# A change to a kernel

A Trainium2 kernel in raw Bass. Each change is traced through the code before it is run; then its result is given, and at the end why.

## The inputs

From the reference program:

~~~python
D_MODEL = 1024
BATCH = 1
SEQ = 1024
DEPTH = 1
DEC_BATCH = 8
DEC_SEQ = 4
PAST_LEN = 2048
PAGE_SIZE = 128
RW_HEADS = 8
RW_HEAD_DIM = 64
RW_WIDTH = RW_HEADS * RW_HEAD_DIM
DECAY_LORA = 64
A_LORA = 64
GATE_LORA = 128
RW_PROJ = 3 * RW_WIDTH + DECAY_LORA + A_LORA + GATE_LORA
RW_SPLITS = (RW_WIDTH, 2 * RW_WIDTH, 3 * RW_WIDTH, 3 * RW_WIDTH + DECAY_LORA, 3 * RW_WIDTH + DECAY_LORA + A_LORA)
LNX_EPS = 64e-5
MLA_HEADS = 8
QK_NOPE = 64
QK_ROPE = 32
V_DIM = 64
Q_LORA = 384
KV_LORA = 256
MLA_WIDTH = MLA_HEADS * V_DIM
MLA_PROJ = Q_LORA + KV_LORA + QK_ROPE
MLA_SCALE = (QK_NOPE + QK_ROPE) ** -0.5
ROPE_THETA = 10000.0
Q_BLOCK = 128
IN_PROJ = MLA_PROJ + RW_PROJ
MIX_WIDTH = RW_WIDTH + MLA_WIDTH
N_MEM = 256
MEM_HEADS = 4
MEM_HEAD_DIM = D_MODEL // MEM_HEADS
MEM_SCALE = MEM_HEAD_DIM ** -0.5
D_FF = 2816
CONV_W = 3
NORM_EPS = 1e-6
kernel_name = 'hymba_rwkv7_mla_memory_convffn_step'
~~~

The reference program's inputs, by name, type and shape:

~~~text
x_prompt: float32 [1, 1024, 1024]
x_sample: float32 [8, 4, 1024]
cache_mla_latent: float32 [1, 160, 128, 256]
cache_mla_krope: float32 [1, 160, 128, 32]
cache_mem_k: float32 [1, 8, 256, 4, 256]
cache_mem_v: float32 [1, 8, 256, 4, 256]
state_rwkv: float32 [1, 8, 8, 64, 64]
state_rwkv_shift: float32 [1, 8, 1792]
state_ffn_conv: float32 [1, 8, 2, 5632]
page_table: int32 [8, 16]
mem_prompt: float32 [1, 256, 1024]
g_mix: float32 [1, 1024]
w_in: float32 [1, 1024, 2464]
q_norm_g: float32 [1, 384]
kv_norm_g: float32 [1, 256]
w_uq: float32 [1, 384, 768]
w_ukv: float32 [1, 256, 1024]
g_mla_out: float32 [1, 512]
rw_mu: float32 [1, 1792]
rw_w0: float32 [1, 512]
rw_w2: float32 [1, 64, 512]
rw_a0: float32 [1, 512]
rw_a2: float32 [1, 64, 512]
rw_g2: float32 [1, 128, 512]
rw_k_k: float32 [1, 512]
rw_k_a: float32 [1, 512]
rw_r_k: float32 [1, 8, 64]
rw_lnx_g: float32 [1, 512]
rw_lnx_b: float32 [1, 512]
w_o: float32 [1, 1024, 1024]
g_mem_q: float32 [1, 1024]
g_mem_kv: float32 [1, 1024]
w_mq: float32 [1, 1024, 1024]
w_mk: float32 [1, 1024, 1024]
w_mv: float32 [1, 1024, 1024]
w_mo: float32 [1, 1024, 1024]
g_ffn: float32 [1, 1024]
w_up: float32 [1, 1024, 5632]
conv_w: float32 [1, 3, 5632]
conv_b: float32 [1, 5632]
w_down: float32 [1, 2816, 1024]
g_final: float32 [1024]
~~~

## The kernel

This version passes the check below. Parts that the changes do not touch are left out, as marked.

~~~python
from contextlib import ExitStack
import numpy as np
import concourse.bass as bass
from concourse import mybir
F32 = mybir.dt.float32
FR = mybir.dt.float32r
I32 = mybir.dt.int32
ALU = mybir.AluOpType
ACT = mybir.ActivationFunctionType
AX = mybir.AxisListType.X
P = 128
D = 1024
TP, NB, TSEQ = 1024, 8, 4
# ... lines 14 to 17 left out
NH, HD = 8, 64
# ... lines 19 to 24 left out
CH = 64
NCH = TP // CH
# ... lines 27 to 29 left out
NM, MH, MD = 256, 4, 256
# ... lines 31 to 46 left out
MK = {}
# ... lines 48 to 106 left out
        self.psum = ctx.enter_context(nc.psum_tensor("psum", [P, 8 * 512], F32))
        self.bank = [self.psum[:, i * 512:(i + 1) * 512] for i in range(8)]
    def sb(self, ctx, name, shape, dt=F32):
        return ctx.enter_context(self.nc.sbuf_tensor(name, shape, dt))
    def at(self, base, name, shape, dt=F32, words=0):
        return self.nc.alloc_sbuf_tensor_at(name, shape, dt, offset=base + 4 * words)
# ... lines 113 to 137 left out
        self.k, self.S = k, {x: k.sem(f"{name}_{x}") for x in ("sums", "root", "inv")}
# ... lines 139 to 152 left out
class TokenScale:
    W = C3 // 4
    def __init__(self, k, name, ctx):
        self.k, self.S = k, {x: k.sem(f"{name}_{x}") for x in ("sums", "root", "inv", "wide", "copied")}
# ... lines 157 to 162 left out
    def widen(self, pe, n, bank):
        W = self.W
# ... lines 165 to 170 left out
    def act(self, act):
        act.wait_ge(self.S["sums"], 1)
        act.activation(self.col[0:self.W, :], self.k.bank[7][0:self.W, 0:T // self.W], ACT.Sqrt,
                       bias=self.k.mask("eps", 1, self.W), scale=1.0 / D).then_inc(self.S["root"], 1)
# ... lines 175 to 177 left out
    def dve(self, dve):
        dve.wait_ge(self.S["root"], 1)
        dve.reciprocal(self.col[0:self.W, :], self.col[0:self.W, :]).then_inc(self.S["inv"], 1)
class NextInput:
    def __init__(self, k, name, gain, H, L, sq):
        self.k, self.gain, self.H, self.L, self.sq = k, gain, H, L, sq
        self.S = {x: k.sem(f"{name}_{x}") for x in ("high", "squared", "low", "added")}
# ... lines 185 to 191 left out
    def dve(self, dve, m):
        x = self.k.x[:, bass.ds(m, 1), :]
        dve.wait_ge(self.S["high"], m + 1)
        dve.scalar_tensor_tensor(self.L[:, bass.ds(m, 1), :], x, self.k.vecs[:, bass.ds(VEC[self.gain] + m, 1)],
                                 self.H[:, bass.ds(m, 1), :].bitcast(F32), ALU.mult, ALU.subtract).then_inc(self.S["low"], 1)
# ... lines 197 to 204 left out
def linear_stage(k, name, w, ep, H, L, slot, part, rows=None, nxt=None, then=()):
# ... lines 206 to 208 left out
    with ExitStack() as ctx:
        norm = TokenScale(k, rows, ctx) if rows else None
        with nc.Block() as block:
# ... lines 212 to 257 left out
            def _(dve):
                def rest(m):
                    dve.wait_ge(w_high, m)
                    dve.tensor_tensor(part[:, m % 2, 1], slot[:, m % 2], part[:, m % 2, 0].bitcast(F32), ALU.subtract).then_inc(w_low, 1)
# ... lines 262 to 282 left out
def proj_stage(k, H, L, x, wide, wv_at, mpw_at):
# ... lines 284 to 286 left out
    S = {n: k.sem(f"pj_{n}") for n in (
        "masks", "vecs", "rot", "sh_in", "w_high", "w_low", "high", "squared", "added", "low", "x_sums", "x_root", "x_inv",
        "made", "taken", "n_sq", "n_added", "n_sums", "n_root", "n_inv", "n_done", "rope", "last", "diff", "first", "shifted", "zero")}
# ... lines 290 to 302 left out
    with ExitStack() as ctx:
# ... lines 304 to 306 left out
        with nc.Block() as block:
# ... lines 308 to 431 left out
            def _(dve):
# ... lines 433 to 436 left out
                def prepare(n, i):
                    dve.wait_ge(S["high"], DK * n + i + 1)
                    dve.wait_ge(S["squared"], DK * n + i + 1)
                    dve.scalar_tensor_tensor(third(L[:, i, :], n), third(x[:, i, :], n), k.vec("g_mix", i),
                                             third(H[:, i, :], n).bitcast(F32), ALU.mult, ALU.subtract).then_inc(S["low"], 1)
# ... lines 442 to 446 left out
                def inverse(n):
                    dve.wait_ge(S["x_root"], n + 1)
                    dve.reciprocal(third(k.acc, n), third(k.acc, n)).then_inc(S["x_inv"], 1)
                    dve.wait_ge(S["x_inv"], n + 1)
# ... lines 451 to 486 left out
                def shift(i):
# ... lines 488 to 491 left out
                    dve.tensor_tensor(t[:, :, 1:T], p[:, :, 0:T - 1], p[:, :, 1:T], ALU.subtract).then_inc(S["diff"], 1)
                    dve.tensor_scalar(t[:, :, 0:1], p[:, :, 0:1], -1.0, None, ALU.mult)
                    dve.wait_ge(S["diff"], i + 1)
                    dve.tensor_tensor(t[:, :, TP:T:TSEQ], sh0[:, one, :], p[:, :, TP:T:TSEQ], ALU.subtract).then_inc(S["first"], 1)
# ... lines 496 to 537 left out
def mla_prompt_stage(k, free_y, cq_low, qabs, qrope):
    nc, io = k.nc, k.io
    S = {n: k.sem(f"mp_{n}") for n in (
        "cq_high", "cq_low", "w_high", "w_low", "q_made", "k_made", "v_made", "ukt_made", "qabs_made", "q_taken", "qr_cos", "qr_sin", "qr_taken",
        "k_taken", "v_taken", "masks", "ukt_taken", "qabs_taken", "s_made", "maxed", "m_ready", "e_done", "r_done",
        "t_made", "t_taken", "o_made", "o_taken", "ot_made", "ot_taken", "kr_there", "out")}
# ... lines 544 to 547 left out
    with ExitStack() as ctx:
# ... lines 549 to 564 left out
        with nc.Block() as block:
            @block.sync
            def _(sp):
                def load(h, j):
                    sp.dma_start(uq[:, j], io["w_uq"][bass.ds(h, 1)].rearrange("a p n -> p (a n)")).then_inc(w_in[j], 16)
                    sp.dma_start(ukv[:, j].rearrange("p k n -> p (k n)"),
                                 io["w_ukv"][bass.ds(h, 1)].rearrange("a p n -> p (a n)")).then_inc(w_in[j], 16)
# ... lines 572 to 582 left out
            def _(pool):
                def divide(i, j, free=True):
# ... lines 585 to 591 left out
                    pool.tensor_tensor(uqp[:, j, 1], uq[:, j], uqp[:, j, 0].bitcast(F32), ALU.subtract).then_inc(S["w_low"], 1)
# ... lines 593 to 598 left out
            def _(pe):
# ... lines 600 to 672 left out
                def values(h, i):
                    pe.wait_ge(S["t_taken"], NG * h + GSUM[i] + 2)
                    pe.wait_ge(S["o_taken"], TILES * h + i + 1)
# ... lines 676 to 678 left out
                    mm.then_inc(S["o_made"], 1)
                def outputs(h, g):
                    pe.wait_ge(S["o_taken"], TILES * h + 4 * g + 5)
# ... lines 682 to 777 left out
            def _(dve):
                for n in range(3):
                    for i in range(QK):
                        dve.wait_ge(S["cq_high"], QK * n + i + 1)
                        dve.tensor_tensor(third(cq_low[:, i, :], n), third(cq[:, i, :], n), third(cq_high[:, i, :], n).bitcast(F32),
                                          ALU.subtract).then_inc(S["cq_low"], 1)
                dve.sem_inc(S["o_taken"], 1)
# ... lines 785 to 818 left out
                def head(it, j, follows=True):
                    h = 2 * it + j
                    for i in range(TILES):
# ... lines 822 to 829 left out
                        dve.wait_ge(S["o_made"], TILES * h + i + 1)
                        dve.wait_ge(S["r_done"], TILES * h + i + 1)
                        dve.tensor_scalar(ot[:, i, j * HD:(j + 1) * HD], B[6][:, 0:HD], rinv[:, i:i + 1], None, ALU.mult)\
                           .then_inc(S["o_taken"], 1)
# ... lines 834 to 847 left out
def mla_sample_stage(k, free_y, free_cq, qabs, qrope, gates):
    nc, io = k.nc, k.io
    R = NH * TSEQ
    GP, GC, NQ, NSLOT = 4, 4 * PAGE, NPG // 4, 3
    S = {n: k.sem(f"ms_{n}") for n in (
        "pg", "w", "gates", "kr0", "qd_zero", "qd", "stack", "big", "minus", "new_made", "nsc", "nmax", "nk",
        "tr_made", "tr_taken", "t_made", "t_taken", "u_taken", "s_made", "gm", "rm", "dm", "b_made", "m_ready", "e_done", "l_sum", "l_diag",
        "pn_made", "pn_taken", "pt_made", "pt_taken", "o_made", "o_taken", "ot_made", "r_done", "ot_taken", "uv_made")}
# ... lines 856 to 863 left out
    ident, ones = k.mask("ident"), k.mask("ones")
    rw, X = k.rw, {n: k.sem(f"sh_{n}") for n in ("diff", "first")}
    with ExitStack() as ctx:
# ... lines 867 to 899 left out
        def load_keys(eng, e):
            eng.wait_ge(S["pg"], 16)
            for b in range(NB):
                if b >= NSLOT:
                    eng.wait_ge(S["o_made"], b - NSLOT + 1)
                for n in LOADED[e]:
                    load_page(eng, e, b, b % NSLOT, n)
        with nc.Block() as block:
# ... lines 908 to 921 left out
            def _(pe):
# ... lines 923 to 945 left out
                def rope_keys(b, n):
# ... lines 947 to 951 left out
                    pe.transpose(xb[:, n * P:(n + 1) * P],
                                 kr[:, b % NSLOT, GP * n:GP * (n + 1), :].rearrange("p a c -> p (a c)"), ident).then_inc(S["tr_made"], 1)
# ... lines 954 to 976 left out
                def probabilities(b):
# ... lines 978 to 980 left out
                    pe.transpose(pn_ps, sc[:, j, GC:], ident).then_inc(S["pn_made"], 1)
# ... lines 982 to 984 left out
                def outputs(b):
# ... lines 986 to 992 left out
                    pe.matmul(o_ps, pnT[:, :], new[:, :], start=False, stop=True, skip_group_check=True).then_inc(S["o_made"], 1)
                def turn_outputs(b):
                    pe.wait_ge(S["l_diag"], b + 1)
                    pe.wait_ge(S["o_taken"], b + 1)
# ... lines 997 to 1042 left out
            def _(act):
# ... lines 1044 to 1070 left out
                for b in range(NB):
                    for n in range(NQ):
# ... lines 1073 to 1078 left out
                        if n and b < NB - 1:
                            if n == 1 and b + 1 >= NSLOT:
                                act.wait_ge(S["o_made"], b + 2 - NSLOT)
# ... lines 1082 to 1085 left out
            def _(dve):
                dve.memset(qd[:, :, :, :], 0.0).then_inc(S["qd_zero"], 1)
                dve.memset(nsc[:, :], NEG).then_inc(S["minus"], 1)
                dve.reduce_sum(stack[:, :], ident.rearrange("p (g r) -> p r g", g=GP), AX).then_inc(S["stack"], 1)
# ... lines 1090 to 1103 left out
                dve.tensor_tensor(tmp[:, :, 1:T], p[:, :, 0:T - 1], p[:, :, 1:T], ALU.subtract).then_inc(X["diff"], 1)
                dve.tensor_scalar(tmp[:, :, 0:1], p[:, :, 0:1], -1.0, None, ALU.mult)
                dve.wait_ge(X["diff"], 1)
                dve.tensor_tensor(tmp[:, :, TP:T:TSEQ], k.sh0[:, m:RWK, :], p[:, :, TP:T:TSEQ], ALU.subtract).then_inc(X["first"], 1)
                dve.wait_ge(X["first"], 1)
                dve.scalar_tensor_tensor(p[:, :, 0:T], tmp[:, :, 0:T], k.vec("rw_mu", m), p[:, :, 0:T], ALU.mult, ALU.add)
                def maximum(b):
# ... lines 1111 to 1115 left out
                    dve.tensor_scalar(dm[:, :], ident, stat[:, 1:2], -SCALE, ALU.mult, ALU.mult).then_inc(S["dm"], 1)
# ... lines 1117 to 1131 left out
                def take_outputs(b):
                    dve.wait_ge(S["o_made"], b + 1)
                    dve.tensor_copy(ol[:, :], o_ps).then_inc(S["o_taken"], 1)
# ... lines 1135 to 1162 left out
def rwkv_prep_stage(k, c, a, kk, keep, tail, w2):
    nc, io, rw = k.nc, k.io, k.rw
    B = k.bank
    S = {n: k.sem(f"rp_{n}") for n in (
        "keep", "own", "zero", "half", "tanh", "z_made", "z_taken", "a_made", "a_taken", "kk", "sq", "ss_made",
        "root", "inv", "bc_made", "bc_taken", "m_squared", "m_sums", "m_added", "m_root", "m_inv", "m_wide", "m_row")}
# ... lines 1169 to 1173 left out
    G, NT = 4, (T + P - 1) // P
# ... lines 1175 to 1178 left out
    with ExitStack() as ctx:
# ... lines 1180 to 1196 left out
        with nc.Block() as block:
# ... lines 1198 to 1224 left out
            def _(pe):
                ident, ones, ends = k.mask("ident"), k.mask("ones", 1), k.mask("pick", 2)
                def gates(q):
                    for n in range(3):
# ... lines 1229 to 1233 left out
                        if i >= 2:
                            pe.wait_ge(S["a_taken"], i - 1)
                        pe.matmul(B[2 + i % 2][:, 0:C3], w2[64:128, q * P:(q + 1) * P], third(rw[64:128, 12, 0:T], n),
                                  start=True, stop=True).then_inc(S["a_made"], 1)
# ... lines 1238 to 1254 left out
                def key_scales(q):
                    if q == 0:
                        pe.wait_ge(S["inv"], 2)
                        pe.wait_ge(S["z_taken"], 3 * G)
                        pe.wait_ge(S["a_taken"], 3 * G)
# ... lines 1260 to 1336 left out
            def _(act):
                def gates(q):
                    for n in range(3):
# ... lines 1340 to 1343 left out
                        act.wait_ge(S["a_made"], i + 1)
                        act.activation(a[:, q, n * C3:(n + 1) * C3], B[2 + i % 2][:, 0:C3], ACT.Tanh,
                                       bias=hb[:, G + q:G + q + 1], scale=0.5).then_inc(S["a_taken"], 1)
# ... lines 1347 to 1417 left out
            def _(dve):
# ... lines 1419 to 1424 left out
                def memory_low(i):
                    dve.wait_ge(M["high"], i + 1)
                    dve.scalar_tensor_tensor(low[:, i, :], mem[:, i, :], k.vec("g_mem_kv", i), high[:, i, :].bitcast(F32),
                                             ALU.mult, ALU.subtract).then_inc(M["low"], 1)
                def rest(s):
                    dve.wait_ge(M["w_high"], s + 1)
                    dve.tensor_tensor(part[:, s % NP, 1], slot[:, s % 2], part[:, s % NP, 0].bitcast(F32), ALU.subtract)\
# ... lines 1432 to 1460 left out
                def keys_scaled(q):
# ... lines 1462 to 1467 left out
                    if q == 0:
                        dve.wait_ge(S["a_taken"], 3 * G)
                    own(dve.tensor_scalar(t[:, :], aq, 1.0, hb[:, 2 * G + q:2 * G + q + 1], ALU.subtract, ALU.mult))
# ... lines 1471 to 1508 left out
                rest(9)
                rest(10)
                keys_scaled(1)
                rest(11)
                rest(12)
                keys_scaled(2)
                mla_added()
                rest(13)
                mla_inverse()
                rest(14)
                keys_scaled(3)
                rest(15)
# ... lines 1521 to 1538 stand in the diff
        ex_ = k.sb(ctx, "rc_exp", [P, 2, 3, 4, CH])
        end = k.sb(ctx, "rc_end", [P, 4, 1])
        prev = k.sb(ctx, "rc_prev", [P, 4, CH])
        KR_ = k.sb(ctx, "rc_KR", [P, 2, 4, 2, CH])
        BK_ = k.sb(ctx, "rc_BK", [P, 2, 4, 3, CH])
        A4_ = k.sb(ctx, "rc_A4", [P, 2, 4, 4, CH])
        W_ = k.sb(ctx, "rc_W", [P, 2, 4, 3, CH])
        tm_ = k.sb(ctx, "rc_tm", [P, 2, 4, 4, CH])
        MV_t = k.sb(ctx, "rc_MV", [P, 2, 4, CH])
        WT_t = k.sb(ctx, "rc_WT", [P, 2, 4, CH])
        SA, St, S1 = [k.at(tail, f"rc_{n}", [P, 4, CH], words=4 * CH * i) for i, n in enumerate(("SA", "S", "S1"))]
        mla_high, mla_low = k.mla_high, k.mla_low
        assert nc.sbuf_base <= mh_at
        pairs = lambda hf: (2 * hf, 2 * hf + 1)
        def pe_products(pe, c_):
# ... lines 1554 to 1577 stand in the diff
                i = 2 * c_ + hf + 1
                pe.wait_ge(S["l_taken"], i)
                pe.wait_ge(S["a_taken"], i)
                pe.wait_ge(S["vt_taken"], i)
                for q, p in enumerate(pairs(hf)):
                    if levels > 2:
                        for h in HALF:
                            pe.matmul(PY[hf][h, at(128 * q)], W[h, p, N_, :], A4[h, p, 0, :], start=True, stop=True)
                    for h in HALF:
                        pe.matmul(PY[hf][h, at(128 * q + 64)], A4[h, p, 0, :], W[h, p, N_, :], start=True, stop=True)
                    for h in HALF:
                        mm = pe.matmul(PY[hf][h, at(MV_ + 64 * q)], A4[h, p, 2, :], tm[h, p, 2, :], start=True, stop=True)
                mm.then_inc(S["lev_made"], 1)
        def pe_levels(pe, c_, levels):
            W, tm = W_[:, c_ % 2], tm_[:, c_ % 2]
            for lev in range(1, levels):
                for hf in range(2):
                    if lev == 1:
                        pe.wait_ge(S["mv_taken"], 2 * c_ + hf + 1)
                    pe.wait_ge(S["n_taken"], 10 * c_ + 2 * (lev - 1) + hf + 1)
                    pe.wait_ge(S["t_taken"], 12 * c_ + 2 * (lev - 1) + hf + 1)
                    for q, p in enumerate(pairs(hf)):
                        for h in HALF:
                            mm = pe.matmul(PV[hf][h, at(64 * q)], W[h, p, N_, :], W[h, p, TT_, :], start=True, stop=True)
                        if lev < levels - 2:
                            for h in HALF:
                                pe.matmul(PY[hf][h, at(128 * q)], W[h, p, N_, :], W[h, p, NT_, :], start=True, stop=True)
                        if lev < levels - 1:
                            for h in HALF:
                                mm = pe.matmul(PY[hf][h, at(128 * q + 64)], W[h, p, NT_, :], W[h, p, N_, :], start=True, stop=True)
                    mm.then_inc(S["lev_made"], 1)
# ... lines 1609 to 1616 stand in the diff
            if n == 0:
                if not isinstance(c_, int) or c_ >= 2:
                    act.wait_ge(S["bd"], 5 * (c_ - 1))
                act.activation(ex_[:, sl, 0], c[:, :, tok], ACT.Exp, scale=DECAY).then_inc(S["exp"], 1)
            elif n == 1:
                act.activation(ex_[:, sl, 1], c[:, :, tok], ACT.Exp, scale=-DECAY).then_inc(S["exp"], 1)
            else:
                act.wait_ge(S["prev"], c_ + 1)
                act.activation(ex_[:, sl, 2], prev[:, :, :], ACT.Exp, scale=DECAY).then_inc(S["exp"], 1)
        def act_common(act, c_, sl, ahead=True, levels=LEVELS):
            W, tm, MV, WT = W_[:, sl], tm_[:, sl], MV_t[:, sl], WT_t[:, sl]
            for hf in range(2):
                pp = slice(2 * hf, 2 * hf + 2)
                act.wait_ge(S["vt_made"], 2 * c_ + hf + 1)
                act.activation(tm[:, pp, :, :].rearrange("p q a n -> p (q a n)"), PY[hf], ACT.Copy).then_inc(S["vt_taken"], 1)
# ... lines 1632 to 1634 left out
            for lev in range(levels - 1):
                for hf in range(2):
                    pp = slice(2 * hf, 2 * hf + 2)
                    act.wait_ge(S["lev_made"], 12 * c_ + 2 * lev + hf + 1)
                    if lev < levels - 2:
                        act.activation(W[:, pp, 0:2, :].rearrange("p q a n -> p q (a n)"), two(PY[hf], 0, 128), ACT.Copy)\
                           .then_inc(S["n_taken"], 1)
                    else:
                        act.activation(W[:, pp, N_, :], two(PY[hf], 0, 128)[:, :, CH:], ACT.Copy).then_inc(S["n_taken"], 1)
                    if lev == 0:
                        act.activation(MV[:, pp, :], two(PY[hf], MV_), ACT.Copy).then_inc(S["mv_taken"], 1)
                if ahead and lev == 0:
                    exponential(act, c_ + 1, 1 - sl, 2)
            if ahead:
                act.wait_ge(S["s_ready"], 4 * (c_ + 1))
                act.activation(end[:, :, :], c[:, :, bass.ds(c_ * CH + CH, 1)], ACT.Exp, scale=DECAY).then_inc(S["end"], 1)
            for hf in range(2):
                pp = slice(2 * hf, 2 * hf + 2)
                act.wait_ge(S["wt_made"], 2 * c_ + hf + 1)
                act.activation(WT[:, pp, :], two(PY[hf], WT_), ACT.Copy).then_inc(S["wt_taken"], 1)
        def decay_before(dve, c_):
            tok = bass.ds(c_ * CH, CH)
            dve.tensor_tensor(prev[:, :, :], c[:, :, tok], keep[:, tok].unsqueeze(1).broadcast_to([P, 4, CH]), ALU.mult)\
               .then_inc(S["prev"], 1)
        def scaled(dve, c_, sl, n):
            tok = bass.ds(c_ * CH, CH)
            KR, BK, ex = KR_[:, sl], BK_[:, sl], ex_[:, sl]
            if n == 0:
                ins = dve.tensor_copy(BK[:, :, 2, :], rw[:, 8:12, tok])
            elif n == 1:
                dve.wait_ge(S["exp"], 3 * c_ + 1)
                ins = dve.tensor_tensor(KR[:, :, 1, :], rw[:, 0:4, tok], ex[:, 0], ALU.mult)
            elif n == 2:
                dve.wait_ge(S["exp"], 3 * c_ + 2)
                ins = dve.scalar_tensor_tensor(BK[:, :, 0, :], b[:, :, tok], 0.5, ex[:, 1], ALU.mult, ALU.mult)
            elif n == 3:
                ins = dve.tensor_tensor(BK[:, :, 1, :], rw[:, 4:8, tok], ex[:, 1], ALU.mult)
            else:
                dve.wait_ge(S["exp"], 3 * c_ + 3)
                ins = dve.tensor_tensor(KR[:, :, 0, :], kk[:, :, tok], ex[:, 2], ALU.mult)
            ins.then_inc(S["bd"], 1)
        def dve_masks(dve, c_, sl, g):
            W, A4 = W_[:, sl], A4_[:, sl]
            for hf in range(2):
                i, pp = 2 * c_ + hf + 1, slice(2 * hf, 2 * hf + 2)
                dve.wait_ge(S["a_made"], i)
                dve.tensor_tensor(W[:, pp, N_, :], two(PV[hf], L_RAW), rm[:, g, 0, :].unsqueeze(1).broadcast_to([P, 2, CH]),
                                  ALU.mult).then_inc(S["l_taken"], 1)
                dve.tensor_tensor(A4[:, pp, :, :].rearrange("p q (j a) n -> p (q j) (a n)", j=2),
                                  PX[hf].rearrange("p (q n) -> p q n", q=4),
                                  rm[:, g, 1:3, :].rearrange("p a n -> p (a n)").unsqueeze(1).broadcast_to([P, 4, P]), ALU.mult)\
                   .then_inc(S["a_taken"], 1)
                dve.wait_ge(S["a_taken"], i)
                dve.scalar_tensor_tensor(W[:, pp, TT_, :], A4[:, pp, 0, :], -1.0,
                                         rm[:, g, 3, :].unsqueeze(1).broadcast_to([P, 2, CH]), ALU.mult, ALU.add)\
                   .then_inc(S["t_taken"], 1)
        def dve_levels(dve, c_, sl, ahead=True, levels=LEVELS):
            W = W_[:, sl]
            for lev in range(1, levels):
                for hf in range(2):
                    pp = slice(2 * hf, 2 * hf + 2)
                    dve.wait_ge(S["lev_made"], 12 * c_ + 2 * lev + hf + 1)
                    dve.wait_ge(S["t_taken"], 12 * c_ + 2 * (lev - 1) + hf + 1)
                    dve.tensor_tensor(W[:, pp, TT_, :], W[:, pp, TT_, :], two(PV[hf], 0), ALU.add)\
                       .then_inc(S["t_taken"], 1)
                if ahead and lev <= 4:
                    scaled(dve, c_ + 1, 1 - sl, lev - 1)
# ... lines 1702 to 1710 stand in the diff
                dve.wait_ge(S["o_made"], 2 * c_ + hf + 1)
# ... lines 1712 to 1718 stand in the diff
                sp.dma_start(rm[:, :, :, :].rearrange("p a b n -> p (a b n)"), io["rwmasks"]).then_inc(S["masks"], 16)
                sp.wait_ge(S["s_ready"], 4 * (NCH + 1))
                for j, h in enumerate(HALF):
                    sp.dma_start(io["o_rwkv_p"].rearrange("(q j) k v -> j k q v", j=2)[j], St[h, :, :]).then_inc(S["out"], 16)
                sp.wait_ge(S["out"], 32)
                sp.wait_ge(k.mem_out, 32)
            @block.gpsimd
            def _(pool):
                pool.memset(St[:, :, :], 0.0).then_inc(S["zero"], 1)
                own = Chain(pool, S["m_own"])
                for c_ in range(NCH):
                    i, n = c_ // 4, c_ % 4 * (T // 4)
                    col = slice(n, n + T // 4)
                    pool.wait_ge(S["s_ready"], 4 * max(c_ + 1, 2))
                    x, high = k.mla[:, i, col], mla_high[:, i, col]
                    own(pool.tensor_tensor(x, x, k.acc[:, col], ALU.mult))
                    own(pool.tensor_tensor(x, x, k.vec("g_mla_out", i).broadcast_to([P, T // 4]), ALU.mult))
                    own(pool.tensor_tensor(high, x, k.mask("ones", 1).broadcast_to([P, T // 4]), ALU.mult))
                    own(pool.tensor_tensor(mla_low[:, i, col], x, high.bitcast(F32), ALU.subtract))
            @block.tensor
            def _(pe):
                def solution(c_):
# ... lines 1741 to 1771 stand in the diff
                    if c_:
                        solution(c_ - 1)
                    pe_first_level(pe, c_, LEVELS)
                    if c_:
                        outputs(c_ - 1)
                    pe_levels(pe, c_, LEVELS)
                solution(NCH - 1)
                outputs(NCH - 1)
            @block.scalar
            def _(act):
                def old_state(c_):
                    act.wait_ge(S["s_ready"], 4 * (c_ + 1))
                    act.wait_ge(S["end"], c_ + 1)
                    for p in range(4):
                        act.activation(S1[:, p, :], St[:, p, :], ACT.Copy, scale=end[:, p, :]).then_inc(S["s1"], 1)
# ... lines 1787 to 1789 left out
                with act.Fori(0, NCH // 2 - 1) as i:
# ... lines 1791 to 1793 left out
                old_state(NCH - 2)
                act_common(act, NCH - 1, 1)
                old_state(NCH - 1)
            @block.vector
            def _(dve):
                dve.wait_ge(S["masks"], 16)
                dve.wait_ge(S["zero"], 1)
                dve.sem_inc(S["s_ready"], 4)
                dve.sem_inc(S["o_taken"], 2)
# ... lines 1803 to 1813 left out
                with dve.Fori(0, NCH // 2 - 1) as i:
                    chunk(2 * i + 1, 1)
                    chunk(2 * i + 2, 0)
                chunk(NCH - 1, 1)
                dve_solution(dve, NCH - 1)
                dve_state(dve, NCH - 1)
        SB = k.at(free_b, "rc_SB", [P, 4, NB, CH])
        EX = k.at(free_kk, "rc_EX", [P, 2, NB, CH])
        bm = k.sb(ctx, "rc_bm", [P, NB])
        G = NCH
        KR, A4, W, tm, MV, WT, ex = KR_[:, 0], A4_[:, 0], W_[:, 0], tm_[:, 0], MV_t[:, 0], WT_t[:, 0], ex_[:, 0]
        PT, PS = (PU[0], PV[0], PU[1], PV[1]), (PX[0], PX[1], PX[0], PX[1])
        with nc.Block() as block:
            @block.sync
            def _(sp):
                sp.dma_start(bm[:, :], io["batchmask"]).then_inc(S["masks"], 16)
                for p in range(4):
                    for j, h in enumerate(HALF):
# ... lines 1832 to 1834 left out
            def _(pool):
                for p in range(4):
                    pool.wait_ge(S["ns_done"], p + 1)
                    for j, h in enumerate(HALF):
# ... lines 1839 to 1841 left out
            def _(pe):
# ... lines 1843 to 1846 left out
                for p in range(4):
                    pe.wait_ge(S["wt_taken"], 2 * G + p // 2 + 1)
                    ut = PT[p]
                    for h in HALF:
                        pe.matmul(ut[h, at(0)], MV[h, p, :], W[h, p, TT_, :], start=True, stop=True)
                    for n in range(NB):
                        t = slice(n * TSEQ, (n + 1) * TSEQ)
                        for h in HALF:
                            mm = pe.matmul(ut[h, t], SB[h, p, n, :], WT[h, p, t], start=False, stop=True,
# ... lines 1856 to 1858 left out
                    for i, h in enumerate(HALF):
                        mm = pe.matmul(PY[p // 2][h, at(64 * (p % 2))], S1[h, p, :], ident[i], start=True, stop=True)
                    mm.then_inc(S["sx_made"], 1)
                    pe.wait_ge(S["sx_taken"], p + 1)
                    o = ut[:, at(O_)]
                    for h in HALF:
                        pe.matmul(o[h, :], SA[h, p, :], A4[h, p, 1, :], start=True, stop=False)
                    for h in HALF:
                        pe.matmul(o[h, :], tm[h, p, 2, :], A4[h, p, 3, :], start=False, stop=True)
                    for n in range(NB):
                        t = slice(n * TSEQ, (n + 1) * TSEQ)
                        for h in HALF:
                            mm = pe.matmul(o[h, t], SB[h, p, n, :], KR[h, p, 1, t], start=False, stop=True, skip_group_check=True)
                    mm.then_inc(S["o_made"], 1)
# ... lines 1873 to 1875 left out
                    for h in HALF:
                        pe.matmul(PS[p][h, :], tm[h, p, 0, :], EX[h, 0].rearrange("p b v -> p (b v)"), start=True, stop=False)
                    for h in HALF:
                        mm = pe.matmul(PS[p][h, :], tm[h, p, 1, :], EX[h, 1].rearrange("p b v -> p (b v)"), start=False, stop=True)
                    mm.then_inc(S["ns_made"], 1)
            @block.scalar
            def _(act):
                act_common(act, G, 0, False, 2)
                for p in range(4):
                    act.wait_ge(S["sx_made"], p + 1)
                    act.activation(SA[:, p, :], PY[p // 2][:, at(64 * (p % 2))], ACT.Copy).then_inc(S["sx_taken"], 1)
            @block.vector
            def _(dve):
# ... lines 1889 to 1891 left out
                for p in range(4):
# ... lines 1893 to 1897 left out
                    for j, x in enumerate((SA[:, p, :], tm[:, p, 2, :])):
                        dve.tensor_tensor(EX[:, j], x.unsqueeze(1).broadcast_to([P, NB, CH]),
                                          bm[:, :].unsqueeze(2).broadcast_to([P, NB, CH]), ALU.mult).then_inc(S["ex"], 1)
                    dve.wait_ge(S["o_made"], 2 * NCH + p + 1)
                    dve.tensor_copy(c[:, p, 1 + TP:1 + T], PT[p][:, at(O_, TS)])
# ... lines 1903 to 1907 left out
                    dve.tensor_tensor(sb, sb, last.unsqueeze(2).broadcast_to([P, NB, CH]), ALU.mult).then_inc(S["ns_done"], 1)
def out_stage(k, y, spare, m_high, m_low, mh_at, q_slot, q_part):
    nc, io, rw, x, mla = k.nc, k.io, k.rw, k.x, k.mla
    B = k.bank
    S = {n: k.sem(f"ro_{n}") for n in (
        "g2", "sig", "gated", "mean", "c_done", "sq", "var", "root", "inv", "rk", "made", "step", "done",
        "y_high", "y_low", "w_high", "w_low", "u_made", "taken", "n_high", "n_sq", "n_low", "n_added",
        "q_first", "q_second", "q_high", "q_low")}
    G, NS, NW, W, HW = 4, 4, 3, C3 // 4, D // 2
# ... lines 1917 to 1934 left out
    with ExitStack() as ctx:
        part = k.sb(ctx, "wo_part", [P, NS, 2, HW], FR)
        with nc.Block() as block:
# ... lines 1938 to 1960 left out
            def _(pe):
                ident, ends = k.masks[0:W, MK["ident"]:MK["ident"] + W], k.mask("pick", 2)
# ... lines 1963 to 2020 left out
            def _(act):
# ... lines 2022 to 2051 left out
                act.activation(vi[0:W], B[2][0:W, 0:12 * 8].rearrange("p (j n) -> p j n", j=12), ACT.Sqrt,
                               bias=k.mask("lnx_eps", 1, W), scale=1.0 / HD).then_inc(S["root"], 1)
# ... lines 2054 to 2069 left out
            def _(dve):
# ... lines 2071 to 2113 left out
                def following(m):
                    dve.wait_ge(S["n_high"], m + 1)
                    dve.scalar_tensor_tensor(m_low[:, m, :], x[:, m, :], k.vec("g_mem_q", m), m_high[:, m, :].bitcast(F32),
                                             ALU.mult, ALU.subtract).then_inc(S["n_low"], 1)
# ... lines 2118 to 2139 left out
                dve.reciprocal(vi[0:W], vi[0:W]).then_inc(S["inv"], 1)
# ... lines 2141 to 2151 left out
                for i in range(units // 2, units):
# ... lines 2153 to 2156 left out
                    if i == units - 4:
                        dve.wait_ge(S["q_high"], 1)
                        dve.tensor_tensor(q_part[:, 0, 1], q_slot[:, 0], q_part[:, 0, 0].bitcast(F32), ALU.subtract).then_inc(S["q_low"], 1)
# ... lines 2160 to 2165 left out
def memory_attention_stage(k, q, kmT, vm, H, L, qt, pr, w, slot, part):
# ... lines 2167 to 2171 left out
    S = {n: k.sem(f"ma_{n}") for n in names + ("q_there",)}
# ... lines 2173 to 2175 left out
    HALF = MH // 2
    with ExitStack() as ctx:
# ... lines 2178 to 2180 left out
        st = k.sb(ctx, "ma_st", [P, 2, 4, MH])
# ... lines 2182 to 2192 left out
        with nc.Block() as block:
            @block.sync
            def _(sp):
# ... lines 2196 to 2201 left out
                with sp.Fori(1, NB // 2) as it:
                    for j in range(2):
                        sp.wait_ge(Z["o_made"], 2 * it + j - 1)
# ... lines 2205 to 2210 left out
            def _(pe):
# ... lines 2212 to 2226 left out
                def values(i, a):
                    pe.wait_ge(S["t_taken"], 2 * i + a + 2)
                    pe.wait_ge(S["o_taken"], 2 * i + a + 1)
# ... lines 2230 to 2233 left out
                    mm.then_inc(S["o_made"], 1)
                def step(i, j, next1, next2, next3):
                    pe.wait_ge(kv_in[j], 16 * (i - j + 2))
                    pe.wait_ge(Z["o_taken"], i + 1)
# ... lines 2238 to 2256 left out
                    mm.then_inc(Z["o_made"], 1)
# ... lines 2258 to 2262 left out
                pe.wait_ge(Z["o_taken"], N + 1)
# ... lines 2264 to 2267 left out
            def _(act):
                act.sem_inc(S["t_taken"], 1)
                def queries(i, j):
                    act.wait_ge(S["s_made"], i - 1)
                    act.activation(qt[:, j, :, :], q[:, :, bass.ds(i * P, P)], ACT.Copy).then_inc(S["q_there"], 1)
# ... lines 2273 to 2300 left out
                act.wait_ge(Z["o_made"], N - 1)
                act.activation(part[:, 0, 0], slot[:, 0], ACT.Copy).then_inc(w_high, 1)
            @block.vector
            def _(dve):
                dve.sem_inc(S["o_taken"], 2)
                dve.memset(zo[:, :], 0.0).then_inc(Z["o_taken"], 1)
                def maxima(i, j):
# ... lines 2308 to 2311 left out
                    dve.tensor_scalar(st[:, j, 1, :], st[:, j, 0, :], -MSCALE, None, ALU.mult).then_inc(S["m_ready"], 1)
                def divide(i, j):
                    dve.wait_ge(S["e_done"], MH * (i + 1))
                    dve.reciprocal(st[:, j, 3, :], st[:, j, 2, :]).then_inc(S["r_done"], 1)
# ... lines 2316 to 2318 left out
                def put(tiles, cols, ps, S, n):
                    dve.wait_ge(S["o_made"], n + 1)
                    dve.tensor_copy(H[:, tiles, cols], ps).then_inc(S["o_high"], 1)
                    dve.wait_ge(S["o_high"], n + 1)
                    dve.tensor_tensor(L[:, tiles, cols], ps, H[:, tiles, cols].bitcast(F32), ALU.subtract).then_inc(S["o_taken"], 1)
                def step(i, j, next1, next2, next3):
# ... lines 2325 to 2341 left out
                    dve.wait_ge(Z["o_made"], i + 1)
                    dve.tensor_tensor(zo[:, :], zo[:, :], z_o, ALU.add).then_inc(Z["o_taken"], 1)
                    if not next1:
                        dve.wait_ge(w_high, 1)
                        dve.tensor_tensor(part[:, 0, 1], slot[:, 0], part[:, 0, 0].bitcast(F32), ALU.subtract).then_inc(w_low, 1)
# ... lines 2347 to 2357 left out
def ffn_stage(k, H, L, hid, hid_full):
# ... lines 2359 to 2365 left out
    S = {n: k.sem(f"ff_{n}") for n in (
        "past_in", "zero", "w_high", "w_low", "up_made", "up_taken", "past", "u_free", "c_first", "c_mid", "c_done", "cap", "tanh",
        "g_done", "hid_full", "hid_high", "hid_low", "down_made", "down_taken",
        "squared", "added", "out")}
# ... lines 2370 to 2372 left out
    with ExitStack() as ctx:
# ... lines 2374 to 2383 left out
        with nc.Block() as block:
# ... lines 2385 to 2442 left out
            def _(act):
# ... lines 2444 to 2460 left out
                def first_tap(i, j):
# ... lines 2462 to 2471 left out
                    act.activation(cv[:, j, :], u[:, j, 2:U], ACT.Identity, bias=k.vecs[:, bass.ds(b0, 1)],
                                   scale=k.vecs[:, bass.ds(w2, 1)]).then_inc(S["c_first"], 1)
# ... lines 2474 to 2514 left out
            def _(dve):
# ... lines 2516 to 2521 left out
                def rest(dst, j, n_tile):
                    dve.wait_ge(S["w_high"], n_tile + 1)
                    dve.tensor_tensor(dst[:, 1], slot[:, j], dst[:, 0].bitcast(F32), ALU.subtract).then_inc(S["w_low"], 1)
# ... lines 2525 to 2555 left out
                def multiply(i, q, buf, between=lambda n: None):
# ... lines 2557 to 2570 left out
                    dve.tensor_tensor(low, full, high.bitcast(F32), ALU.subtract).then_inc(S["hid_low"], 1)
# ... lines 2572 to 2761 left out
def kernel(**inputs):
# ... lines 2763 to 2803 left out
    st = lambda a, n: tile(a.reshape(n, NH, HD, HD).transpose(0, 1, 3, 2))[None]
# ... lines 2805 to 2810 left out
~~~

## The check

Each version is built for the chip and then run in the instruction-level simulator with its race detector on. The run must end, and the outputs must be finite and agree with the reference within bounds. A version can fail by a data race, a semaphore race, a deadlock, NaN or inf, wrong values, a read of memory that it has not written, or a refusal by the build. The simulator fills memory that was never written with NaN and refuses most reads of bytes that still belong to an earlier tile. The race detector takes semaphore waits and drains, with what follows from them, as order. Queue order serves between TensorE's matmuls and transposes, except in the row-tile case below; on another engine it does not order a compute instruction's write after an earlier compute instruction's read, whatever the distance. It also counts as data races, when nothing orders them, two engines on one PSUM bank and 32-partition quadrant, reads included; two matmuls from different row tiles of one tiling mode into one bank and quadrant; and two Pool instructions in which different Q7 cores both read or both write the same 16 partitions, the cores being counted from each operand's start partition. A wait on an engine's compute instruction covers its earlier compute instructions. Most reads of SBUF or PSUM bytes last written under another tensor's name are refused, padding included.

## Change 1, to the kernel above

~~~diff
--- before.py
+++ after.py
@@ -1521,18 +1521,21 @@
 LEVELS = 6
 DECAY = -0.5 * float(np.exp(-0.5))
 HALF = slice(0, HD), slice(HD, P)
+def tokens(c_, hf):
+    return HALF[::-1] if hf and c_ < NCH else HALF
 def rwkv_chunk_stage(k, c, b, kk, keep, free_b, free_kk, tail, mh_at):
     nc, io, rw = k.nc, k.io, k.rw
     S = {n: k.sem(f"rc_{n}") for n in (
         "masks", "zero", "prev", "exp", "bd", "a_made", "vt_made", "a_taken", "l_taken", "vt_taken",
         "lev_made", "n_taken", "t_taken", "mv_taken", "wt_made", "wt_taken", "sa_made", "sa_taken",
-        "o_made", "o_taken", "end", "s1", "s_ready", "out",
+        "o_made", "o_taken", "sa_first", "o_first", "end", "s1", "s_ready", "out",
         "ut_made", "ut_taken", "m_own", "sb_in", "sx_made", "sx_taken", "ex", "ns_made", "sum", "ns_done")}
     NT_, N_, TT_ = 0, 1, 2
     PX, PY, PV, PU = [[k.bank[4 * hf + n] for hf in range(2)] for n in range(4)]
     two = lambda bank, lo, w=CH: bank[:, lo:lo + 2 * w].rearrange("p (q n) -> p q n", q=2)
     at = lambda n, w=CH: slice(n, n + w)
     L_RAW, MV_, WT_, SA_, ST_, O_ = 128, 256, 384, 0, 128, 256
+    SA2_, O2_ = 0, 128
     ident = [k.masks[h, MK["ident"] + j * HD:MK["ident"] + (j + 1) * HD] for j, h in enumerate(HALF)]
     with ExitStack() as ctx:
         rm = k.sb(ctx, "rc_masks", [P, 2, 4, CH])
@@ -1554,24 +1557,32 @@
             sl = c_ % 2
             KR, BK = KR_[:, sl], BK_[:, sl]
             pe.wait_ge(S["bd"], 5 * (c_ + 1))
-            for hf in range(2):
-                for q, p in enumerate(pairs(hf)):
-                    for j in range(2):
-                        for h in HALF:
-                            pe.matmul(PX[hf][h, at(256 * q + 128 * j, 128)], BK[h, p, j, :],
+            if 2 <= c_ < NCH:
+                pe.wait_ge(S["o_taken"], 2 * c_)
+            for q in range(2):
+                for j in range(2):
+                    for hf in range(2):
+                        p = 2 * hf + q
+                        for h, t in zip(HALF, tokens(c_, hf)):
+                            pe.matmul(PX[hf][t, at(256 * q + 128 * j, 128)], BK[h, p, j, :],
                                       KR[h, p].rearrange("p a n -> p (a n)"), start=True, stop=True)
-                    for h in HALF:
-                        mm = pe.matmul(PV[hf][h, at(L_RAW + 64 * q)], KR[h, p, 0, :], BK[h, p, 0, :], start=True, stop=True)
-                mm.then_inc(S["a_made"], 1)
-            for hf in range(2):
-                if c_:
-                    pe.wait_ge(S["wt_taken"], 2 * (c_ - 1) + hf + 1)
-                for q, p in enumerate(pairs(hf)):
-                    for j in range(4):
-                        for i, h in enumerate(HALF):
-                            mm = pe.matmul(PY[hf][h, at(256 * q + 64 * j)], BK[h, p, j, :] if j < 3 else KR[h, p, 0, :], ident[i],
+                for hf in range(2):
+                    p = 2 * hf + q
+                    for h, t in zip(HALF, tokens(c_, hf)):
+                        mm = pe.matmul(PV[hf][t, at(L_RAW + 64 * q)], KR[h, p, 0, :], BK[h, p, 0, :], start=True, stop=True)
+                    if q:
+                        mm.then_inc(S["a_made"], 1)
+            if c_:
+                pe.wait_ge(S["wt_taken"], 2 * c_)
+            for q in range(2):
+                for j in range(4):
+                    for hf in range(2):
+                        p = 2 * hf + q
+                        for i, (h, t) in enumerate(zip(HALF, tokens(c_, hf))):
+                            mm = pe.matmul(PY[hf][t, at(256 * q + 64 * j)], BK[h, p, j, :] if j < 3 else KR[h, p, 0, :], ident[i],
                                            start=True, stop=True)
-                mm.then_inc(S["vt_made"], 1)
+                        if q and j == 3:
+                            mm.then_inc(S["vt_made"], 1)
         def pe_first_level(pe, c_, levels):
             W, A4, tm = W_[:, c_ % 2], A4_[:, c_ % 2], tm_[:, c_ % 2]
             for hf in range(2):
@@ -1609,8 +1620,8 @@
             for hf in range(2):
                 pe.wait_ge(S["t_taken"], 12 * c_ + 2 * (levels - 1) + hf + 1)
                 for q, p in enumerate(pairs(hf)):
-                    for h in HALF:
-                        mm = pe.matmul(PY[hf][h, at(WT_ + 64 * q)], tm[h, p, 3, :], W[h, p, TT_, :], start=True, stop=True)
+                    for h, t in zip(HALF, tokens(c_, hf)):
+                        mm = pe.matmul(PY[hf][h, at(WT_ + 64 * q)], tm[t, p, 3, :], W[t, p, TT_, :], start=True, stop=True)
                 mm.then_inc(S["wt_made"], 1)
         def exponential(act, c_, sl, n):
             tok = bass.ds(1 + c_ * CH, CH)
@@ -1702,9 +1713,12 @@
                     if lev == 4:
                         scaled(dve, c_ + 1, 1 - sl, 4)
         def dve_solution(dve, c_):
-            for hf in range(2):
-                dve.wait_ge(S["sa_made"], 2 * c_ + hf + 1)
-                dve.tensor_scalar(SA[:, 2 * hf:2 * hf + 2, :], two(PU[hf], SA_), -1.0, None, ALU.mult).then_inc(S["sa_taken"], 1)
+            dve.wait_ge(S["sa_made"], 2 * c_ + 1)
+            dve.tensor_scalar(SA[:, 0:2, :], two(PU[0], SA_), -1.0, None, ALU.mult).then_inc(S["sa_taken"], 1)
+            dve.wait_ge(S["sa_made"], 2 * c_ + 2)
+            dve.tensor_scalar(SA[:, 2:4, :], two(PU[1], SA_), -1.0, None, ALU.mult).then_inc(S["sa_first"], 1)
+            dve.wait_ge(S["sa_first"], c_ + 1)
+            dve.tensor_tensor(SA[:, 2:4, :], SA[:, 2:4, :], two(PX[1], SA2_), ALU.subtract).then_inc(S["sa_taken"], 1)
         def dve_state(dve, c_):
             dve.wait_ge(S["s1"], 4 * (c_ + 1))
             for hf in range(2):
@@ -1712,7 +1726,11 @@
                 for q, p in enumerate(pairs(hf)):
                     dve.scalar_tensor_tensor(St[:, p, :], PU[hf][:, at(ST_ + 64 * q)], end[:, p, :], S1[:, p, :],
                                              ALU.mult, ALU.add).then_inc(S["s_ready"], 1)
-                dve.tensor_copy(c[:, 2 * hf:2 * hf + 2, bass.ds(1 + c_ * CH, CH)], two(PU[hf], O_)).then_inc(S["o_taken"], 1)
+                out = c[:, 2 * hf:2 * hf + 2, bass.ds(1 + c_ * CH, CH)]
+                dve.tensor_copy(out, two(PU[hf], O_)).then_inc(S["o_first"] if hf else S["o_taken"], 1)
+                if hf:
+                    dve.wait_ge(S["o_first"], c_ + 1)
+                    dve.tensor_tensor(out, out, two(PX[hf], O2_), ALU.add).then_inc(S["o_taken"], 1)
         with nc.Block() as block:
             @block.sync
             def _(sp):
@@ -1741,31 +1759,44 @@
                     W, MV, WT = W_[:, c_ % 2], MV_t[:, c_ % 2], WT_t[:, c_ % 2]
                     pe.wait_ge(S["s_ready"], 4 * (c_ + 1))
                     pe.wait_ge(S["o_taken"], 2 * (c_ + 1))
-                    for hf in range(2):
-                        pe.wait_ge(S["wt_taken"], 2 * c_ + hf + 1)
-                        for q, p in enumerate(pairs(hf)):
-                            for h in HALF:
-                                pe.matmul(PU[hf][h, at(SA_ + 64 * q)], W[h, p, TT_, :], MV[h, p, :], start=True, stop=False)
-                            for h in HALF:
-                                mm = pe.matmul(PU[hf][h, at(SA_ + 64 * q)], WT[h, p, :], St[h, p, :], start=False, stop=True)
-                        mm.then_inc(S["sa_made"], 1)
+                    pe.wait_ge(S["wt_taken"], 2 * c_ + 2)
+                    inverse = lambda hf, q, t: pe.matmul(PU[hf][t, at(SA_ + 64 * q)], W[t, 2 * hf + q, TT_, :], MV[t, 2 * hf + q, :],
+                                                         start=True, stop=(hf == 1))
+                    for q in range(2):
+                        for t in tokens(c_, 1):
+                            inverse(1, q, t)
+                    pe.wait_ge(S["a_taken"], 2 * min(c_ + 2, NCH))
+                    for q in range(2):
+                        for t in tokens(c_, 0):
+                            inverse(0, q, t)
+                        for hf in (0, 1) if q else (1, 0):
+                            p = 2 * hf + q
+                            out = PX[hf][:, at(SA2_ + 64 * q)] if hf else PU[hf][:, at(SA_ + 64 * q)]
+                            for h, t in zip(HALF, tokens(c_, hf)):
+                                mm = pe.matmul(out[t, :], WT[h, p, :], St[h, p, :], start=(hf == 1), stop=True)
+                            if q:
+                                mm.then_inc(S["sa_made"], 1)
                 def outputs(c_):
                     KR, A4, tm = KR_[:, c_ % 2], A4_[:, c_ % 2], tm_[:, c_ % 2]
-                    for hf in range(2):
-                        pe.wait_ge(S["sa_taken"], 2 * c_ + hf + 1)
-                        for q, p in enumerate(pairs(hf)):
-                            st, o = at(ST_ + 64 * q), at(O_ + 64 * q)
-                            for h in HALF:
-                                pe.matmul(PU[hf][h, st], tm[h, p, 0, :], SA[h, p, :], start=True, stop=False)
-                            for h in HALF:
-                                pe.matmul(PU[hf][h, st], tm[h, p, 1, :], tm[h, p, 2, :], start=False, stop=True)
-                            for h in HALF:
-                                pe.matmul(PU[hf][h, o], St[h, p, :], KR[h, p, 1, :], start=True, stop=False)
-                            for h in HALF:
-                                pe.matmul(PU[hf][h, o], SA[h, p, :], A4[h, p, 1, :], start=False, stop=False)
-                            for h in HALF:
-                                mm = pe.matmul(PU[hf][h, o], tm[h, p, 2, :], A4[h, p, 3, :], start=False, stop=True)
-                        mm.then_inc(S["o_made"], 1)
+                    pe.wait_ge(S["sa_taken"], 2 * c_ + 2)
+                    for q in range(2):
+                        st, o = at(ST_ + 64 * q), at(O_ + 64 * q)
+                        each = [(hf, 2 * hf + q, h, t) for hf in range(2) for h, t in zip(HALF, tokens(c_, hf))]
+                        for hf, p, h, t in each:
+                            pe.matmul(PU[hf][h, st], tm[t, p, 0, :], SA[t, p, :], start=True, stop=False)
+                        for hf, p, h, t in each:
+                            pe.matmul(PU[hf][h, st], tm[t, p, 1, :], tm[t, p, 2, :], start=False, stop=True)
+                        for hf, p, h, t in each:
+                            out = PX[hf][h, at(O2_ + 64 * q)] if hf else PU[hf][h, o]
+                            pe.matmul(out, St[h, p, :], KR[h, p, 1, :], start=True, stop=(hf == 1))
+                        for hf, p, h, t in each:
+                            pe.matmul(PU[hf][h, o], SA[t, p, :], A4[t, p, 1, :], start=(hf == 1), stop=False)
+                        for hf in range(2):
+                            p = 2 * hf + q
+                            for h, t in zip(HALF, tokens(c_, hf)):
+                                mm = pe.matmul(PU[hf][h, o], tm[t, p, 2, :], A4[t, p, 3, :], start=False, stop=True)
+                            if q:
+                                mm.then_inc(S["o_made"], 1)
                 pe.wait_ge(S["zero"], 1)
                 for c_ in range(NCH):
                     pe_products(pe, c_)
~~~

### Trace

Step 1. The hunks in order.
- `tokens(c_, hf)` gives swapped halves for hf=1 when `c_ < NCH`. New semaphores are `sa_first` and `o_first`; new columns are SA2_=0 and O2_=128.
- `pe_products`: new order and new output halves in PX, PV and PY, with waits on `o_taken` and a joint `wt_taken`.
- The WT product: PY[hf][h] from tm[t], W[t].
- `dve_solution`: SA pairs 2,3 in two steps, from PU[1] and PX[1].
- `dve_state`: c pairs 2,3 in two steps, from PU[1] and PX[1].
- `solution` and `outputs`: reordered; hf=1 is split between PU[1] and PX[1]; new wait on `a_taken`.

Step 2. Do the halves agree? For hf=1, h=0:64, t is 64:128. Products contract channels at h and write tokens at t: PX[1][t] gives A4[t], PV[1][t] gives W[t], PY[1][t] gives tm[t]. DVE and ACT stay in their partitions. First level and levels use A4, W and tm of one half, so MV and TT also sit at t. WT is `tm[t, p, 3, :]` with `W[t, p, TT_, :]` into `PY[hf][h, ...]`: channels at h. `WT[h], St[h]` gives tokens at t, so SA is at t. `tm[t], SA[t]` gives PU[1][h], state at h, and the o terms all end at h. Every operand pair shares its partitions. At c_=NCH `tokens` returns HALF, so the sample block keeps its layout. The contents of `rm` are not printed; the swap needs them equal in both halves.

Step 3. Is the arithmetic unchanged? For hf=1, SA = -PU[1] - PX[1], where the old code negated the sum. c = PU[1] (SA·A4 + tm·A4) + PX[1] (St·KR): the same three terms. For hf=0, inverse has start=True, then WT·St has start=False, as before.

Step 4. Does a start flag destroy an open sum? By the Trainium skill, `first_mm` clears bits over the bank and the written quadrants.
- PU[0] in `solution`: q=0 runs inverse(0,0), then its accumulation, both before inverse(0,1). No other start lies between.
- PU[1]: both inverses are complete single matmuls.
- `outputs`, q=0: st starts, st accumulates, then o starts. For hf=0 that start is St·KR, followed by two accumulations. For hf=1 the start is SA·A4 (`start=(hf == 1)`), followed by tm·A4. q=1 starts after q=0 has closed; data stays, only bits go.
- PX[1] products are each start and stop.
No sum is lost.

Step 5. Can two row tiles meet in one bank and quadrant? The row is the operand half, the column the output half.
- PX[1]: products and WT·St are row h, column t; `outputs` writes St·KR at row h, column h. Quadrant 0 thus gets row 64 and later row 0. Between them stands `pe.wait_ge(S["sa_taken"], 2 * c_ + 2)`, whose DVE instruction waited for `sa_made` 2c_+2, the last WT·St. Back again, products of c_+2 wait on `o_taken`.
- PU[1]: inverse is row t, column t; outputs row t, column h. The same `sa_taken` separates them, and `o_taken` 2(c_+1) separates them from the next inverse.
- PV[1]: products cross, levels do not. `l_taken` and `a_taken` precede the levels; the WT step's `t_taken` wait for both hf precedes the next products.
- PY[1]: crossing transposes, then the straight first level after `vt_taken`; straight levels, then crossing WT after the last `t_taken`, whose DVE add waited on the last `lev_made`. Next products wait for `wt_taken` 2c_.
All of these are separated by waits.

Step 6. PX[1] against DVE, with numbers. `o_taken` starts at 2. In loop trip 1: products(1), then solution(0), which waits `a_taken` 2·min(2,NCH)=4, so both masks of chunk 1 have read PX before WT·St writes it. Outputs(0) then writes columns 128:256. state(0) reads them and lifts `o_taken` to 4. Trip 2: products(2) waits 2·2=4. Trip 8: waits 16 = 2+2·7, the end of state(6). Trip 15: solution(14) waits 32. The final solution(15) waits min(17,16)·2=32, already met. Products(1) has no `o_taken` wait, but nothing has used PX as output space by then, and first_level(0) waited for chunk 0's masks.

Step 7. PSUM bank sharing within a chunk. `sa_made` comes after q=1: hf=0 first, then hf=1. DVE's PU[0] read may overlap PE writing PX[1], another bank. PU[1] and PX[1] are read after 2c_+2, when `solution` is over. `a_made` for hf=0 follows every PX write; only PV[1] remains. `o_made` for hf=0 leaves only PU[1] writes, and state's hf=0 reads PU[0]. For `vt_made` the remainder is PY[1]. Collisions are excluded.

Step 8. DVE's new second instructions. `sa_first` is waited at c_+1 before SA is read and rewritten; `o_first` likewise for c. Each has one increment per chunk from one instruction, so no other increment can meet the wait. Each has one PSUM input and one SBUF input, fp32. `o_taken` and `sa_taken` still rise by two per chunk. SA overwritten while PE reads it? `sa_made` of chunk c_ follows solution's `o_taken` wait, after the earlier outputs. The c region has the same bytes as the old copy; ACT's `end` read of its last column is behind `s1`, waited at the top of `dve_state`.

Step 9. Deadlock. Does the `o_taken` wait before products(c_) need something later on PE? State(c_-2) needs outputs(c_-2), issued in trip c_-1, and `s1`. Moreover ACT already waits `s_ready` 4c_ before WT of c_-1, so the following transposes depended on that state before. DVE's closing lines, chunk(NCH-1) followed by solution and state of NCH-1, place state(c_-2) in chunk(c_-1). That wait closes.

The `a_taken` wait in solution(c_-1) needs masks(c_) ahead of `dve_solution(c_-1)` on DVE. The body of `chunk` is left out. PE's order (products, solution) fits masks first, but the printed lines do not prove it.

Step 10. Legality and space. Row 0 with column 64 is a proper 64×64 tile position under the Trainium skill: row from operands, column from output. No SBUF is added. Two semaphores are added; how `k.sem` allocates is left out, so the total cannot be formed. Python-level `c_` on PE is an int, so `tokens` and `2 <= c_ < NCH` evaluate at build time; on the two new semaphores DVE compares only `c_ + 1`.

Step 11. Weighing. No printed line gives a fault. The riskiest new access is PX[1], shared by products, WT·St and St·KR from crossing row tiles and read by DVE. It is closed by `pe.wait_ge(S["a_taken"], 2 * min(c_ + 2, NCH))`, the `sa_taken` wait and `pe.wait_ge(S["o_taken"], 2 * c_)`. The remaining doubts are the unseen DVE `chunk` order, which could mean a deadlock, the semaphore total and the contents of `rm`, which are not printed. The forecast is a pass.

Verdict before the run: it passes the check (chance of passing: 82 in 100).

### Result

The version passed the check. It also gave the right result on a Trainium2 chip.

## Why change 1 passed

A near version failed with a data race:

~~~text
PsumBankConflict: PSUM bank conflict (core 0): DVE READ(psum) and the earlier PE WRITE(psum) both use PSUM bank 3, partitions 0-31, and nothing orders them: the earlier instruction is PE instruction #4117 and engine DVE is only synchronized with PE instructions through #4116.
Prior Instruction I-10584 :  PE Matmult out=[dt.float32@psum_set+1600:[[4096, 64], [1, 64]]] in=[dt.float32@rc_S_10132_set+64:[[256, 64], [1, 64]], dt.float32@rc_WT_set+64:[[512, 64], [1, 64]]] start_tensor_calc=False stop_tensor_calc=True tile_size=(64, 64) tile_position=(0, 0) 
[cut]
~~~

From that version to this one:

~~~diff
--- before.py
+++ after.py
@@ -1770,5 +1770,5 @@
                         for t in tokens(c_, 0):
                             inverse(0, q, t)
-                        for hf in (1, 0):
+                        for hf in (0, 1) if q else (1, 0):
                             p = 2 * hf + q
                             out = PX[hf][:, at(SA2_ + 64 * q)] if hf else PU[hf][:, at(SA_ + 64 * q)]
~~~

`PU[hf]` is bank `4 * hf + 3`, so `PU[0]` is bank 3 and `PX[1]` is bank 4. In `solution` the counter `sa_made` rises only under `if q:`, after each half's WT·St matmuls.

DVE waits for `2 * c_ + 1` and reads `two(PU[0], SA_)`. It waits for `2 * c_ + 2` before it touches `PU[1]` and `PX[1]`. The first increment must therefore follow the last bank 3 write.

`for hf in (0, 1) if q else (1, 0):` does that: at q=1 the hf=0 matmuls come first, and PE then has only bank 4 left to write. At q=0 nothing is incremented, so that order cannot release DVE.

The near version used `(1, 0)` at q=1 too. Its first increment came after the `PX[1]` matmuls, with the `PU[0]` ones still to come. The message fits: the PE write at `psum_set+1600` is bank 3 (1536) plus 64, from `rc_S` and `rc_WT` at +64, which is pair 1. DVE is synchronised only through #4116, and the write is #4117. The DVE instruction is cut off; it is likely the `SA[:, 0:2, :]` read.

The rule of bank and quadrant comes from the message, and the PSUM page of the Trainium skill agrees.

The trace in hindsight. Step 7 decided it: "`sa_made` comes after q=1: hf=0 first, then hf=1", leaving only `PX[1]`, another bank, to be written during DVE's `PU[0]` read. That is the exact order the near version had reversed. Step 11 named the shared use of `PX[1]` as the riskiest access instead, and its three waits do recount. The pass settles, for this program, the doubts left open on omitted lines: the order of masks and solution in DVE's `chunk` (step 9), the semaphore total (step 10) and the equality of the `rm` halves (step 2). The closing of step 9's `o_taken` wait also leaned on an inferred `chunk` body.

To carry over. When a reordered matmul loop increments one counter for several banks, match each count to the banks its reader opens behind it, and check that the last write to each of those banks is issued no later than the matmul that carries that increment.
